# A change to a kernel

A Trainium2 kernel in raw Bass. Each change is traced through the code before it is run; then its result is given, and at the end why.

## The inputs

From the reference program:

~~~python
D_MODEL = 1024
BATCH = 1
SEQ = 512
DEPTH = 2
HEAD_DIM = 64
EPS = 1e-6
NEG_INF = -1e30
A_HEADS = 8
A_BRANCHES = ((128, 1), (512, 4), (2048, 16))
T5_BUCKETS = 32
T5_MAX_DIST = 1024
B_HEADS = 8
B_Q_RANK = 768
B_KV_RANK = 256
B_NOPE = 64
B_ROPE = 32
B_V = 64
ROPE_BASE = 10000.0
ATTN_BLOCK = 128
C_GROUPS = 8
C_GROUP_W = 64
C_CHUNK = 128
C_WIDTH = C_GROUPS * C_GROUP_W
D_HEADS = 8
GRID_W = 64
NA_ROWS = 8
NA_COLS = 16
FFN_HIDDEN = -(-8 * D_MODEL // (3 * 256)) * 256
A_WIDTH = A_HEADS * HEAD_DIM
D_WIDTH = D_HEADS * HEAD_DIM
EVEN_IN = 3 * A_WIDTH + B_Q_RANK + B_KV_RANK + B_ROPE
EVEN_MIX = A_WIDTH + B_HEADS * B_V
ODD_IN = 2 * C_WIDTH + 3 * D_WIDTH
ODD_MIX = C_WIDTH + D_WIDTH
N_EVEN = (DEPTH + 1) // 2
N_ODD = DEPTH // 2
DEPTH_2 = 1
HEAD_SIZE = 64
D_RWKV = D_MODEL
N_HEADS_RWKV = D_RWKV // HEAD_SIZE
DECAY_RANK = 64
AAA_RANK = 64
GATE_RANK = 128
VRES_RANK = 32
D_CONV = D_MODEL
CONV_WIDTH = 31
D_FF = 4 * D_MODEL
RMS_EPS = 1e-6
LN_EPS = 1e-5
DEPTH_3 = 1
def setup_inputs(seed=0):
    out = dict(first_inputs(seed))
    for name, value in second_inputs(seed + 1).items():
        if name != "x":
            out[name + "_2"] = value
    for name, value in third_inputs(seed + 2).items():
        if name != "x":
            out[name + "_3"] = value
    return out
def setup_inputs(seed=0):
    import zlib
    import numpy as np
    out = dict(_drawn_inputs(seed))
    spreads = {}
    factors = {'w_decay_up_2': 5.265,
     'k_k_2': 2.712,
     'gn_gain_2': 4.637,
     'gn_bias_2': 8.0,
     'conv_b_2': 8.0,
     'conv_ln_gain_2': 4.426,
     'conv_ln_bias_2': 8.0,
     'rel_bias_3': 6.65,
     'norm_mix_g_3': 3.576,
     'm_conv_w_3': 3.237,
     'm_conv_b_3': 200.0,
     'm_norm_g_3': 27.861,
     'da_lambda_3': 8.0,
     'da_norm_g_3': 25.915,
     'norm_ffn_g_3': 4.461,
     'ffn_conv_b_3': 4.79,
     'norm_ple_g_3': 200.0,
     'w_ple_gate_3': 28.744,
     'norm_final_g_3': 24.369,
     'p_3': 8.0,
     'w_ple_3': 8.0}
    for name, (base, spread) in spreads.items():
        noise = np.random.default_rng([zlib.crc32(name.encode()), seed]).standard_normal(out[name].shape)
        drawn = base * np.exp(spread * noise) if base else spread * noise
        out[name] = __import__('jax').numpy.asarray(drawn.astype(out[name].dtype))
    for name, factor in factors.items():
        out[name] = (out[name] * factor).astype(out[name].dtype)
    return out
~~~

## The kernel

This version passes the check below. Parts that the changes do not touch are left out, as marked.

~~~python
import math
from contextlib import ExitStack
import numpy as np
import concourse.bass as bass
from concourse import mybir
F32 = mybir.dt.float32
F32R = mybir.dt.float32r
ACT = mybir.ActivationFunctionType
ALU = mybir.AluOpType
AX = mybir.AxisListType.X
P = 128
S = 512
ST = S // P
D = 1024
DT = D // P
# ... lines 16 to 23 left out
NEG = -1e30
# ... lines 25 to 30 left out
        self.sem = ctx.enter_context(nc.semaphore(name))
        self.step, self.credit = step, credit
        self.base = credit * step
    def done(self, n):
        return (n + 1) * self.step + self.base
    def freed(self, n, depth):
        return (n + 1 - depth) * self.step + self.base
    def advance(self, n):
        self.base += n * self.step
# ... lines 40 to 50 left out
def constants():
# ... lines 52 to 57 left out
    out["c_logtimes"] = np.tile(np.where(times > 0, np.log(np.maximum(times, 1)), NEG).astype(f), (8, 1))
    out["c_causal_d"] = np.tile(np.where(d <= 0, 0, NEG).astype(f), (8, 1))
# ... lines 60 to 71 left out
    sq = [i == j, np.ones((P, P), bool), i + j == P - 1, same,
# ... lines 73 to 86 left out
NTOP = 4
# ... lines 88 to 98 left out
def build(nc, a, out, scratch, stop=None):
    top = ExitStack()
    with top:
        counts = []
        def sem(name, step=1, credit=0):
# ... lines 104 to 117 left out
        dve_took = sem("dve_took")
        act_half = sem("act_half")
        dve_half = sem("dve_half")
        loaded = sem("loaded", 16)
        vecs_here = sem("vecs_here", 16)
        bands_here = sem("bands_here", 16)
        padded = sem("padded", 16)
# ... lines 125 to 130 left out
        tail_sq = sem("tail_sq")
        tail_hi = sem("tail_hi")
        tail_sum = sem("tail_sum")
# ... lines 134 to 137 left out
        turned = sem("turned")
# ... lines 139 to 158 left out
        mq = {n: sem("mq_" + n, 16 if n == "table" else 1) for n in ("table", "sq", "sum", "lo", "stat", "root", "ready", "kpe")}
# ... lines 160 to 162 left out
        en = {n: sem("en_" + n) for n in ("turned", "p_t", "ple", "rounded", "cut", "stat", "root", "scaled", "sg", "sig", "xdone", "sq", "sum", "y", "col", "rcol",
                                          "out_act", "out_dve")}
        mx = {n: sem("mx_" + n, 16 if n in ("spilled", "back") else 1) for n in ("both", "stat", "root", "shaped", "hi", "lo", "rounded", "cut", "act", "dve", "glu", "prod", "own", "zsum", "mean",
# ... lines 166 to 184 left out
        sqsum, r_row = work[:, 2, :], work[:, 3, :]
        r_col = sb(top, "r_col", [P, ST])
        squares = sb(top, "squares", [P, NTOP, P])
# ... lines 188 to 193 left out
        bank = [top.enter_context(nc.psum_tensor(f"bank{i}", [P, S], F32)) for i in range(8)]
# ... lines 195 to 207 left out
        def plain(w, kt, c0, cols, k0=0):
# ... lines 209 to 214 left out
        def paired(w, n, width, second, c0=0):
# ... lines 216 to 224 left out
        def run_ahead(sp, g, used, between=None):
# ... lines 226 to 233 left out
        def tail_on_act(act, n, gain, both=None):
            act.wait_ge(dve_took.sem, dve_took.done(n))
            if n >= 3:
                act.wait_ge(tail_sum.sem, tail_sum.done(n - 3))
            if both:
                act.activation(work[:, n % 2, :] if n else both["one"], x[:, n, :], ACT.Square)
                act.activation(both["tmp"][n % 2] if n else sqsum, x[:, n, :], ACT.Square, scale=both["gain"](n)).then_inc(tail_sq.sem, 1)
            else:
                act.activation(work[:, n % 2, :] if n else sqsum, x[:, n, :], ACT.Square).then_inc(tail_sq.sem, 1)
            if gain:
                act.activation(h_hi[:, n, :], x[:, n, :], ACT.Copy, scale=gain(n)).then_inc(tail_hi.sem, 1)
        def tail_on_dve(dve, n, gain):
            dve.wait_ge(tail_hi.sem, tail_hi.done(n))
            dve.scalar_tensor_tensor(h_cut[:, n, :], x[:, n, :], gain(n), h_hi[:, n, :].bitcast(F32), ALU.mult, ALU.subtract)
        def tail_on_pool(pool, both=None):
            pool.wait_ge(tail_sq.sem, tail_sq.done(0))
            for n in range(1, DT):
                pool.wait_ge(tail_sq.sem, tail_sq.done(n))
                if both:
                    pool.tensor_tensor(both["one"], both["one"], work[:, n % 2, :], ALU.add)
                pool.tensor_tensor(sqsum, sqsum, both["tmp"][n % 2] if both else work[:, n % 2, :], ALU.add)
                pool.drain().then_inc(tail_sum.sem, 1)
        def tail_over(gain):
            tail_sq.advance(DT)
            tail_sum.advance(DT - 1)
            if gain:
                tail_hi.advance(DT)
        def root_on_act(act, eps_col=0):
            act.wait_ge(summed.sem, summed.done(0))
            act.activation(r_row, bank[7][:], ACT.Sqrt, bias=eps[:, eps_col:eps_col + 1], scale=1.0 / D)
            act.activation(r_col[:], bank[6][:, 0:ST], ACT.Sqrt, bias=eps[:, eps_col:eps_col + 1], scale=1.0 / D).then_inc(rooted.sem, 1)
        def sums_on_pe(pe, joined=False):
            if joined:
                pe.wait_ge(joined_sums.sem, joined_sums.done(0))
            nc.tensor.matmul(bank[7][:], ones, sqsum, start=True, stop=True)
            for t in range(ST):
                last = nc.tensor.matmul(bank[6][:, t:t + 1], sqsum[:, t * P:(t + 1) * P], ones[:, 0:1], start=True, stop=True)
            last.then_inc(summed.sem, 1)
        def project(g, lo, hi=None, src=None, cut_here=(), scalar=None, vector=None, kts=None, group=1, tiles=None, mode="ch", cols=None,
# ... lines 273 to 279 stand in the diff
            nxt = plan[g["at"] + 1] if g["at"] + 1 < len(plan) and g.get("ahead", True) else None
            cut_next = split and nxt is not None and nxt["split"] and not nxt["fresh"]
            if cut_next:
                nxt["precut"] = True
            fresh = split and not g.get("precut")
            cut_here = list(cut_here)
            kts = kts or (lambda j: (0, len(lo)))
# ... lines 287 to 295 left out
            for t, f, ms in ((act_took, scalar, scalar_tiles), (dve_took, vector, vector_tiles)):
# ... lines 297 to 311 left out
            def here(dve, j, i=None):
                slot = slot_of(j)
                dve.wait_ge(weights_here[slot].sem, weights_here[slot].done(g["dmas"] * (j // 2 + 1) - 1) + (0 if i is None else i * (16 * g["dmas"])))
            def pe_slab(pe, j, i=None):
# ... lines 316 to 333 left out
                for m, size in enumerate(sizes):
                    ps = bank[half[j] * 4 + m]
                    if rms and i is None and j == 1 and m == 2:
                        pe.wait_ge(rooted.sem, rooted.done(0))
                    if pe_wait:
                        pe_wait(pe, j, m)
                    order = k_order or range(nk)
                    for k in order:
# ... lines 342 to 344 left out
                        if mode_of(j) == "ch":
                            to, wc, ac = ps[0:size, :], slice(off, off + size), slice(0, None)
                        else:
                            to, wc, ac = ps[:, 0:width], slice(0, width), slice(m * P, (m + 1) * P)
                        if split:
                            parts = [(w_hi[:, k, wc], hi[k0 + k][:, ac]), (w_hi[:, k, wc], lo[k0 + k][:, ac]), (w[:, k, wc], hi[k0 + k][:, ac])]
                        else:
                            parts = [(w[:, k, wc], lo[k0 + k][:, ac])]
                        for q, (p_w, p_a) in enumerate(parts):
                            lhs, rhs = (p_w, p_a) if mode_of(j) == "ch" else (p_a, p_w)
# ... lines 355 to 361 stand in the diff
                if not final[j] or len(tiles(j)) < 3:
                    if at_two:
                        at_two()
                    at_two = None
                if not final[j]:
                    return
                add = 0 if i is None else i
                jj = j if i is None else i * 2 + j
                n_own = up_to[j]
                for m in range(len(tiles(j))):
                    if at_two and m == 2:
                        at_two()
                    if m in ms(j):
                        eng.wait_ge(tile_done.sem, tile_done.done(cum[j] + m) + add * 8)
                        ps = bank[half[j] * 4 + m]
                        last = f(eng, jj, m, ps, n_own if i is None else i * up_to[2] + n_own, j % 2)
                        if last is not None:
                            last.then_inc(t.sem, 1)
                        if tail and t is dve_took and n_own > 0:
                            tail_on_dve(eng, n_own - 1, tail)
# ... lines 382 to 416 left out
            def round_first(act):
                if fresh:
                    here(act, 0)
                    for part in slab_halves():
                        act.activation(ring_hi[:, s0, part], ring[:, s0, part], ACT.Copy).then_inc(rounded.sem, 1)
                for k in cut_here:
                    if outer and k >= 16:
                        act.wait_ge(tile_done.sem, tile_done.done(cum[2 * (k // 8 - 1)] - 1))
                    act.activation(hi[k], src[k], ACT.Copy).then_inc(rounded.sem, 1)
            def cut_tiles(dve, j):
                if j < n:
                    k0, nk = kts(j)
                    for k in range(k0, k0 + nk):
                        if k in cut_here and first_of[k] == j:
                            dve.wait_ge(rounded.sem, rounded.done(skip + cut_here.index(k)))
                            dve.tensor_tensor(lo[k], src[k], hi[k].bitcast(F32), ALU.subtract).then_inc(cut_acts.sem, 1)
# ... lines 433 to 437 left out
            def cut_and_take(dve):
# ... lines 439 to 443 left out
                if join is not None:
                    dve.scalar_tensor_tensor(sqsum, join, EPS, sqsum, ALU.mult, ALU.add).then_inc(joined_sums.sem, 1)
                if fresh:
                    for q, part in enumerate(slab_halves()):
                        dve.wait_ge(rounded.sem, rounded.done(q))
                        last = dve.tensor_tensor(ring_cut[:, s0, part], ring[:, s0, part], ring_hi[:, s0, part].bitcast(F32), ALU.subtract)
                    last.then_inc(cut.sem, 1)
# ... lines 451 to 456 stand in the diff
                    dve_first(dve)
                take(0)
                if dve_second:
                    dve_second(dve)
                if looped:
                    with dve.Fori(0, pairs) as i:
# ... lines 463 to 466 left out
                for j in range(2 + 2 * pairs if looped else 2, n):
# ... lines 468 to 470 left out
                    if dve_body:
                        dve_body(dve, j)
# ... lines 473 to 477 left out
                if tail:
                    tail_on_dve(dve, DT - 1, tail)
# ... lines 480 to 503 left out
            with nc.Block() as block:
# ... lines 505 to 548 left out
                if tail or pool_body or pool_tail:
                    @block.gpsimd
                    def _(pool):
                        if pool_body:
                            if rms:
                                pool.wait_ge(scaled.sem, scaled.done(0))
                            over_slabs(pool, lambda e, j, i=None: pool_body(e, j if i is None else i * 2 + j))
# ... lines 556 to 562 left out
            if split:
                rounded.advance(skip + len(cut_here))
                cut.advance(n)
                cut_acts.advance(len(cut_here))
            if rms:
                summed.advance(1)
                rooted.advance(1)
# ... lines 570 to 575 stand in the diff
                t.advance(up_to[n])
        def norm(src, n, gain, dst, eps_col=0, shift=None, tail=None):
            sq, root = h_hi_f, r_row
            with nc.Block() as block:
                @block.scalar
                def _(act):
                    for k in range(n):
                        act.activation(sq[:, k, :], src[:, k, :], ACT.Square).then_inc(squared.sem, 1)
# ... lines 584 to 590 left out
                def _(pe):
                    for k in range(n):
                        pe.wait_ge(squared.sem, squared.done(k))
                        last = nc.tensor.matmul(bank[0][:], ones, sq[:, k, :], start=k == 0, stop=k == n - 1)
                    last.then_inc(summed.sem, 1)
                @block.vector
                def _(dve):
# ... lines 598 to 600 left out
                    for k in range(n):
# ... lines 602 to 605 left out
                        if tail:
                            last.then_inc(dve_took.sem, 1)
# ... lines 608 to 621 left out
        def tok_to_ch(src, tiles, take, extra_act=None):
            with nc.Block() as block:
                @block.tensor
                def _(pe):
                    for k in range(tiles):
                        if k >= 4:
                            pe.wait_ge(dve_took.sem, dve_took.done(k - 4))
                        for t in range(ST):
                            last = nc.tensor.transpose(bank[k % 4][:, t * P:(t + 1) * P], src[:, t, k * P:(k + 1) * P], ident)
                        last.then_inc(turned.sem, 1)
                @block.vector
                def _(dve):
                    for k in range(tiles):
                        dve.wait_ge(turned.sem, turned.done(k))
                        take(dve, k, bank[k % 4]).then_inc(dve_took.sem, 1)
# ... lines 637 to 640 left out
        def load_stage(*pairs):
            with nc.Block() as block:
                @block.sync
                def _(sp):
                    for dst, src in pairs:
                        sp.dma_start(dst, src).then_inc(loaded.sem, 16)
# ... lines 647 to 674 left out
        def attention(pairs, rows, q_of, k_of, scale, v_of, vdim, store, band=None, ops=None, causal=False, wide=None, at=h, beneath=None, each_pair=None, act_extra=None, dve_extra=None):
            U, AHEAD = 8, 2
            with ExitStack() as ctx:
# ... lines 678 to 696 left out
                with nc.Block() as block:
# ... lines 698 to 732 left out
                    def _(dve):
# ... lines 734 to 742 left out
                        def peak(i, u):
# ... lines 744 to 750 left out
                            else:
                                dve.tensor_reduce(negmax[:, b:b + 1], sc_ps[u % 4][:], AX, ALU.max, negate=True).then_inc(maxed.sem, 1)
# ... lines 753 to 777 left out
                    def _(act):
                        def expo(i, u):
# ... lines 780 to 782 left out
                            act.activation(probs[:, u % 4, 0:keys(u)], biased[:, b, 0:keys(u)] if band is not None else sc_ps[u % 4][:], ACT.Exp,
                                           bias=negmax[:, b:b + 1], scale=1.0 if band is None else -1.0, accum_out=den[:, u:u + 1]).then_inc(exped.sem, 1)
# ... lines 785 to 821 left out
        def ev_words(c, cols=512):
# ... lines 823 to 831 left out
        def split_k(w, chunks, cols=1024):
# ... lines 833 to 876 left out
        def ple_words(sp, slot):
            return [sp.dma_start(slot[:, 0:ST * 256].rearrange("p (t c) -> p t c", t=ST), a["p_3"].rearrange("(t p) c -> p t c", p=P)),
                    sp.dma_start(slot[:, ST * 256:ST * 256 + 2 * D].rearrange("p (k c) -> p k c", k=2), a["w_ple_3"].rearrange("(k p) c -> p k c", p=P))]
# ... lines 880 to 886 left out
        def toeplitz_rows(band, table, hd):
            return band[:, hd, :], bass.AP(tensor=table.tensor, offset=hd * P * (2 * S - 1), ap=[[1, P], [1, BAND]])
        lay0 = ExitStack()
        q_a, q_a_cut = sb_both(lay0, "q_a", [P, 4, S])
        k_a_, v_a, v_b = (sb(lay0, n_, [P, 4, S]) for n_ in ("k_a0", "v_a", "v_b"))
        c_qkv, c_qkv_cut = sb_both(lay0, "c_qkv", [P, 8, S])
        c_hi_f, c_hi = sb_both(lay0, "c_hi", [P, 8, S])
        o_tok = c_hi_f[:, 0:4, :]
        q_b, k_b = h[0:96, :, :], h_hi_f[0:96, :, :]
# ... lines 896 to 916 stand in the diff
                    sp.dma_start(rpb[:, 48:79], a["od_rpb"].rearrange("h r c -> (h r) c")).then_inc(grid_stored.sem, 16)
                    sp.wait_ge(dve_half.sem, dve_half.done(3))
                    sp.dma_start(tab_a[:, 0, :], toep[:, 0, 0:2 * S - 1]).then_inc(rows_stored.sem, 16)
                    sp.dma_start(tab_d[:, 0, :], toep[0:4, 1, 0:2 * S - 1]).then_inc(stored.sem, 16)
                    sp.wait_ge(grid_stored.sem, grid_stored.done(0))
# ... lines 922 to 986 stand in the diff
            consts_made.advance(1)
            turned.advance(DT + 4)
            dve_took.advance(DT)
            dve_half.advance(4)
        def cut_beneath(g, tiles):
            slot = g["s0"]
            halves = [slice(0, SLAB // 2), slice(SLAB // 2, SLAB)]
            def on_act(act, i, u):
                if i == 2 and 2 <= u < 6:
                    src, lo, hi = tiles[u - 2]
                    act.activation(hi, src, ACT.Copy).then_inc(early_hi.sem, 1)
# ... lines 998 to 1002 left out
            def on_dve(dve, i, u):
                if i == 2 and 3 <= u < 7:
                    src, lo, hi = tiles[u - 3]
                    dve.wait_ge(early_hi.sem, early_hi.done(u - 3))
                    dve.tensor_tensor(lo, src, hi.bitcast(F32), ALU.subtract)
                if i == 3 and u in (2, 4):
                    part = halves[u // 2 - 1]
                    dve.wait_ge(early_hi.sem, early_hi.done(3 + u // 2))
                    last = dve.tensor_tensor(ring_cut[:, slot, part], ring[:, slot, part], ring_hi[:, slot, part].bitcast(F32), ALU.subtract)
# ... lines 1012 to 1021 left out
        def upright(band, heads, here, ops, add=None, raw=None):
# ... lines 1023 to 1025 left out
            with nc.Block() as block:
# ... lines 1027 to 1039 left out
                def _(dve):
                    for c in range(0, n, 2):
                        to, ps = write(dve, c)
                        if add is None:
                            dve.tensor_copy(to, ps).then_inc(dve_took.sem, 1)
                        else:
                            dve.tensor_tensor(*(v.rearrange("p (a c) -> p a c", c=64) for v in (to, ps)),
                                              add[:].unsqueeze(1).broadcast_to([P, width // 64, 64]), ALU.add).then_inc(dve_took.sem, 1)
# ... lines 1048 to 1065 left out
        def ending(gain):
# ... lines 1067 to 1083 left out
            with ExitStack() as ctx:
                p_t, ple, sg, otok = sb(ctx, "p_t", [P, 2, S]), sb(ctx, "ple", [P, DT, S]), sb(ctx, "sg3", [P, DT, S]), sb(ctx, "otok", [P, ST, D])
                sq_last = work[:, 0, :]
                with nc.Block() as block:
# ... lines 1088 to 1097 left out
                    def _(pe):
# ... lines 1099 to 1102 left out
                        for k in P_TILES:
                            for t in range(ST):
                                last = nc.tensor.transpose(tile_of(k)[:, t * P:(t + 1) * P], p_tok[:, t, k * P:(k + 1) * P], ident)
                            last.then_inc(en["turned"].sem, 1)
                        nc.tensor.matmul(bank[6][:], ones, sqsum, start=True, stop=True).then_inc(en["stat"].sem, 1)
# ... lines 1108 to 1147 left out
                    def _(act):
# ... lines 1149 to 1154 left out
                        act.activation(r_row, bank[6][:], ACT.Sqrt, bias=eps[:, 0:1], scale=1.0 / D).then_inc(en["root"].sem, 1)
# ... lines 1156 to 1158 left out
                        def after(n):
# ... lines 1160 to 1165 left out
                            act.activation(sq_last if n == DT - 1 else work[:, n % 2, :] if n else sqsum, x[:, n, :], ACT.Square).then_inc(en["sq"].sem, 1)
# ... lines 1167 to 1175 left out
                        act.activation(r_col[:], bank[7][:, 0:ST], ACT.Sqrt, bias=eps[:, 0:1], scale=1.0 / D).then_inc(en["rcol"].sem, 1)
# ... lines 1177 to 1222 left out
        def heads_to_channels(t, ss, factor, take, first=None, then=None):
            with nc.Block() as block:
# ... lines 1225 to 1237 left out
                def _(dve):
# ... lines 1239 to 1246 left out
                    for k in (0, 2):
# ... lines 1248 to 1250 left out
                        last.then_inc(dve_half.sem, 1)
                    for k in range(4):
                        dve.wait_ge(turned.sem, turned.done(k))
# ... lines 1254 to 1257 left out
                def _(pe):
                    for k in range(4):
# ... lines 1260 to 1263 left out
                        last.then_inc(turned.sem, 1)
# ... lines 1265 to 1411 left out
        def rwkv(rkv, a_t, ld, gate):
# ... lines 1413 to 1419 left out
            with ExitStack() as ctx:
# ... lines 1421 to 1442 left out
                heads = [slice(0, 64), slice(64, 128)]
# ... lines 1444 to 1478 left out
                with nc.Block() as block:
                    @block.tensor
                    def _(pe):
# ... lines 1482 to 1508 left out
                        def turned(to, src):
# ... lines 1510 to 1592 left out
                    def _(dve):
# ... lines 1594 to 1640 left out
                        for T in range(TURNS + 1):
# ... lines 1642 to 1702 left out
                            if not new:
                                def split_half(n):
                                    dve.wait_ge(early_hi.sem, early_hi.done(n))
                                    part = halves[n]
# ... lines 1707 to 1903 left out
        def mixing_front(z, gl, rkv, lo, keep, r_final, ld, a_t):
# ... lines 1905 to 1958 left out
            with nc.Block() as block:
# ... lines 1960 to 2024 left out
                        act.activation(tmp[k % 2] if k else total, z[:, k, :], ACT.Square).then_inc(mx["sq"].sem, 1)
# ... lines 2026 to 2076 left out
                def _(dve):
# ... lines 2078 to 2119 left out
                    for k in range(DT + 1):
                        if k < DT:
                            dve.scalar_tensor_tensor(h[:, k, :], x[:, k, :], gain_fm[:, k:k + 1], r_both, ALU.mult, ALU.mult).then_inc(mx["shaped"].sem, 1)
                        if k > 0:
                            until(dve, "hi", k - 1)
                            dve.scalar_tensor_tensor(h_cut[:, k - 1, :], h[:, k - 1, :], mod[:, k - 1:k], h_hi[:, k - 1, :].bitcast(F32),
                                                     ALU.add, ALU.subtract).then_inc(mx["lo"].sem, 1)
# ... lines 2127 to 2131 left out
                    for k in range(DT):
                        dve.scalar_tensor_tensor(x[:, k, :], x[:, k, :], vec("final1", k), r_final, ALU.mult, ALU.mult).then_inc(mx["xr"].sem, 1)
                    for q, (sl, m, kind, t) in enumerate(tiles):
                        ps = bank[q % BANKS]
                        if sl == NS:
# ... lines 2137 to 2141 left out
                            if kind == "g":
                                tile_here(dve, q)
                                until(dve, "act", act_of[first[NS - 1] + 3])
                                dve.tensor_tensor(gl[:, t, :], gl[:, t, :], ps[:], ALU.mult).then_inc(mx["dve"].sem, 1)
# ... lines 2146 to 2150 left out
                        if kind == "glu" and m >= 2:
                            n = 2 * t + m - 2
                            until(dve, "act", act_of[q])
                            dve.tensor_tensor(gl[:, n, :], bank[(q - 2) % BANKS][:], gl[:, n, :], ALU.mult).then_inc(mx["dve"].sem, 1)
                            ready.append(n)
                            spare[0] -= COST["glu"]
                        elif kind in ("rkv", "lo"):
# ... lines 2158 to 2163 left out
                            dve.scalar_tensor_tensor(to, ps[:], keep[:, n:n + 1], to, ALU.mult, ALU.add).then_inc(mx["dve"].sem, 1)
                            if kind == "lo" and m == 1:
                                dve.drain().then_inc(mx["lo_in"].sem, 1)
# ... lines 2167 to 2172 left out
                        if q == MEAN_AT - 1:
# ... lines 2174 to 2178 left out
                            last.then_inc(mx["zsum"].sem, 1)
                            until(dve, "mean", 0)
                            for k in range(DT):
                                dve.tensor_tensor(z[:, k, :], z[:, k, :], row, ALU.subtract).then_inc(mx["centered"].sem, 1)
# ... lines 2183 to 2186 left out
                def _(pool):
# ... lines 2188 to 2193 left out
                    pool.drain().then_inc(mx["partsum"].sem, 1)
                    until(pool, "sq", 0)
                    for k in range(1, DT):
                        until(pool, "sq", k)
                        pool.tensor_tensor(total, total, tmp[k % 2], ALU.add)
                        pool.drain().then_inc(mx["sqsum"].sem, 1)
# ... lines 2200 to 2207 left out
        def gated_ffn(g_gu, g_down, tail, with_modulation=False):
            with ExitStack() as ctx:
# ... lines 2210 to 2216 left out
                def silu(act, j):
                    for m in range(2):
                        act.wait_ge(dve_took.sem, dve_took.done(j * 4 + m))
# ... lines 2220 to 2224 left out
                early = cut_early(hidden, hidden_cut, hidden_hi, lambda act: act.wait_ge(dve_took.sem, dve_took.done(15)))
# ... lines 2226 to 2259 left out
                project(g_gu, hcut, hhi, rms=True, vector=gate_and_mul, act_body=gu_act, pool_body=gu_pool, early=early,
                        sp_body=gu_sp, pe_body=gu_pe, pe_wait=gu_pe_wait, dve_body=gu_dve, sp_last=lambda sp: fetch(sp, GU - 2))
# ... lines 2262 to 2286 left out
                def both_squares(act):
                    for n in range(DT):
                        act.wait_ge(dve_took.sem, dve_took.done(n))
# ... lines 2290 to 2292 left out
                        act.activation(ada_w[:, n % 2, :] if n else sum_fx, x[:, n, :], ACT.Square, scale=vec("final1", n)).then_inc(both_sq.sem, 1)
# ... lines 2294 to 2300 left out
                down_background(g_down, hidden, hidden_cut, hidden_hi,
                                dict(sp_body=down_sp, act_body=down_act, pool_body=down_pool, pe_body=down_pe, pe_wait=down_pe_wait, dve_body=down_dve,
# ... lines 2303 to 2309 left out
        with lay0:
            with ExitStack() as ctx:
# ... lines 2312 to 2318 left out
                def swapped_columns(dve, j, words):
# ... lines 2320 to 2352 left out
                def c_on_act(act, j):
                    if j in (1, 2):
                        for k in range(4 * j - 4, 4 * j):
                            act.wait_ge(dve_took.sem, dve_took.done(k))
# ... lines 2357 to 2359 left out
                            act.activation(ssq[:, k // 6, :] if k in (0, 6) else work[:, k % 2, :], c_qkv[:, k, :], ACT.Square).then_inc(mq["sq"].sem, 1)
# ... lines 2361 to 2368 left out
                def c_on_pool(pool, j):
# ... lines 2370 to 2374 left out
                def c_on_dve(dve, j):
                    if j in (2, 3):
                        for k in range(4 * j - 8, 4 * j - 4):
                            until(dve, "sq", k)
                            dve.scalar_tensor_tensor(c_qkv_cut[:, k, :], c_qkv[:, k, :], c_gain(k), c_hi[:, k, :].bitcast(F32), ALU.mult, ALU.subtract).then_inc(mq["lo"].sem, 1)
# ... lines 2380 to 2404 left out
                def roots_read(pe, j, m):
                    if j == 6 and m == 1:
                        until(pe, "root", 0)
                def rows_gone(eng):
                    eng.wait_ge(rows_stored.sem, rows_stored.done(0))
                    eng.wait_ge(stored.sem, stored.done(1))
                def table_here(sp, j):
# ... lines 2412 to 2422 stand in the diff
                    mq[name].advance(n)
            def to_o_tok(dve, i, u, ps, r):
                return dve.tensor_scalar(o_tok[:, u // 2, (i * 2 + u % 2) * HD:(i * 2 + u % 2 + 1) * HD], ps[:, 0:HD], r, None, ALU.mult)
            def bands_in(sp):
                for hd in range(8):
                    sp.dma_start(*toeplitz_rows(band_raw, tab_a, hd)).then_inc(bands_a.sem, 16)
# ... lines 2429 to 2431 left out
            attention(4, 96, lambda i: q_b[:, 2 * i:2 * i + 2, :], lambda i: k_b[:, 2 * i:2 * i + 2, :], 96 ** -0.5,
                      lambda i, u, t: v_b[:, t, (i * 2 + u % 2) * HD:(i * 2 + u % 2 + 1) * HD], HD, to_o_tok, wide=(q_b_hi, k_b_hi, h_cut, h_hi), at=c_qkv,
                      beneath=bands_in)
            tok_to_ch(o_tok, 4, lambda dve, k, ps: dve.tensor_copy(c_hi_f[:, 4 + k, :], ps[:]))
# ... lines 2436 to 2440 left out
            cut_act, cut_dve, cut_over = cut_beneath(g_ev_out, [(c_hi_f[:, k, :], c_hi[:, k, :], c_qkv_cut[:, k, :]) for k in range(4, 8)])
# ... lines 2442 to 2447 left out
            project(g_ev_out, [b[:, k, :] for b, n in ((q_a_cut, 0), (c_hi, 4)) for k in range(n, n + 4)], [c_qkv_cut[:, k, :] for k in range(8)],
                    src=[b[:, k, :] for b, n in ((q_a, 0), (c_hi_f, 4)) for k in range(n, n + 4)],
                    cut_here=range(4), k_order=[4, 5, 6, 7, 0, 1, 2, 3], vector=add_to_x, tail=lambda k: vec("norm_ffn0", k))
        gated_ffn(g_gu0, g_down0, lambda k: vec("norm_mix1", k))
        with ExitStack() as lay1:
# ... lines 2453 to 2460 left out
            with ExitStack() as ctx:
# ... lines 2462 to 2521 left out
                def mix_and_turn(pe):
                    pe.wait_ge(dve_took.sem, dve_took.done(7))
# ... lines 2524 to 2530 left out
                    for k in range(4):
                        for t in range(ST):
                            last = nc.tensor.transpose(bank[k][:, t * P:(t + 1) * P], o_tok[:, t, k * P:(k + 1) * P], ident)
                        last.then_inc(mg["turned"].sem, 1)
# ... lines 2535 to 2548 left out
                project(g_od_in, hcut, hhi, rms=True, scalar=keep_od, scalar_tiles=lambda j: () if j in (2, 3) else (0, 1, 2, 3),
                        vector=lambda dve, j, m, ps, n, s: dve.tensor_tensor((q_d, k_d)[j - 2][:, m, :], ps[:], r_row, ALU.mult),
                        vector_tiles=lambda j: (0, 1, 2, 3) if j in (2, 3) else (), mode=lambda j: "ch" if j in (2, 3) else "tok", cols=lambda j: 512,
                        sp_body=words_here, sp_last=lambda sp: bands_of(sp, early_heads), sp_end=late_bands, pe_body=turn_weights, pe_wait=weights_taken,
                        act_body=gating_on_act, dve_body=gating_on_dve, pe_tail=mix_and_turn, dve_tail=gate, act_tail=turned_out)
# ... lines 2554 to 2574 left out
        with ExitStack() as blk2:
            with ExitStack() as lay2:
# ... lines 2577 to 2586 left out
                def x_back(sp, j):
                    if j == 1:
                        for k in range(DT):
                            sp.dma_start(x[:, k, :], spill(k)).then_inc(mx["back"].sem, 16)
                def add_modulated(dve, j, m, ps, n, s):
                    if n == 0:
                        dve.wait_ge(mx["back"].sem, mx["back"].done(DT - 1))
                    return dve.scalar_tensor_tensor(x[:, n, :], ps[:], mod[:, 16 + n:17 + n], x[:, n, :], ALU.mult, ALU.add)
                project(g_out2, [rkv_cut[:, k, :] for k in range(DT)] + [z_cut[:, k, :] for k in range(DT)], [rkv_cut[:, DT + k, :] for k in range(2 * DT)],
                        src=[rkv[:, k, :] for k in range(DT)] + [z[:, k, :] for k in range(DT)], cut_here=range(2 * DT), kts=g_out2["kts"], group=2,
# ... lines 2597 to 2617 left out
        with ExitStack() as lay3:
            (hm, hm_cut), (hd_t, hd_cut) = sb_both(lay3, "hm", [P, MH, S]), sb_both(lay3, "hd", [P, MH, S])
            r_keep = sb(lay3, "r_keep", [P, S])
            with ExitStack() as mid:
# ... lines 2622 to 2624 left out
                with ExitStack() as ctx:
# ... lines 2626 to 2658 left out
                    def prepare_on_act(act, j):
# ... lines 2660 to 2671 left out
                        if j == 5:
                            act.wait_ge(dve_took.sem, dve_took.done(11))
# ... lines 2674 to 2841 left out
            project(g_gates3, hcut + [b[:, k, :] for b in (hm_cut, hd_cut) for k in range(4)], hhi + [branch_hi[:, k, :] for k in range(DT)],
                    src=[None] * DT + branches, cut_here=range(DT, 2 * DT), kts=g_gates3["kts"], vector=gate_or_join, act_body=gate3, dve_body=final_x)
# ... lines 2844 to 2929 left out
~~~

## The check

Each version is built for the chip and then run in the instruction-level simulator with its race detector on. The run must end, and the outputs must be finite and agree with the reference within bounds. A version can fail by a data race, a semaphore race, a deadlock, NaN or inf, wrong values, a read of memory that it has not written, or a refusal by the build. The simulator fills memory that was never written with NaN and refuses most reads of bytes that still belong to an earlier tile.

## Change 1, to the kernel above

~~~diff
--- before.py
+++ after.py
@@ -273,7 +273,7 @@
                     looped=False, scalar_tiles=(0, 1, 2, 3), vector_tiles=(0, 1, 2, 3), outer=False, rms=False, tail=None, act_body=None,
                     pool_body=None, early=None, late_from=DT, sp_body=None, pe_body=None, pe_wait=None, dve_body=None, sp_last=None,
                     act_tail=None, pool_tail=None, join=None, both=None, dve_first=None, dve_second=None, slab_pre=None, pe_tail=None, dve_tail=None,
-                    sp_end=None, k_order=None):
+                    sp_end=None, k_order=None, add_squares=None):
             split = hi is not None
             assert split == g["split"]
             n, s0 = g["n"], g["s0"]
@@ -355,7 +355,9 @@
                             last = nc.tensor.matmul(to, lhs, rhs, start=st and q == 0, stop=sp_ and q == len(parts) - 1)
                     off += size
                     last.then_inc(tile_done.sem, 1)
-                    if rms and i is None and j == 0 and m == 1:
+                    if rms and i is None and j == 0 and m == (2 if add_squares else 1):
+                        if add_squares:
+                            pe.wait_ge(tail_sum.sem, tail_sum.done(0))
                         sums_on_pe(pe, join is not None)
             def taker(eng, taking, j, i=None, at_two=None):
                 t, f, ms, up_to = taking
@@ -451,6 +453,8 @@
                 cut_tiles(dve, 0)
                 cut_slab(dve, 1)
                 cut_tiles(dve, 1)
+                if add_squares:
+                    add_squares(dve)
                 if rms:
                     reciprocals(dve)
                 if dve_first:
@@ -570,6 +574,8 @@
                 scaled.advance(1)
             if join is not None:
                 joined_sums.advance(1)
+            if add_squares:
+                tail_sum.advance(1)
             if tail:
                 tail_over(tail)
             for t, _, _, up_to in takers:
@@ -896,21 +902,27 @@
         band_raw = ring[:].rearrange("p s c -> p (s c)")[:, 0:8 * BAND].rearrange("p (h j) -> p h j", h=8)
         band_a = pool_words[:, 0:8 * BAND].rearrange("p (h j) -> p h j", h=8)
         with ExitStack() as ctx:
-            xtok = h[:].rearrange("p k s -> p (k s)").rearrange("p (t d) -> p t d", t=ST)
+            xtok = c_qkv[:].rearrange("p k s -> p (k s)").rearrange("p (t d) -> p t d", t=ST)
             flat_of = lambda t: t[:].rearrange("p k s -> p (k s)")
             onehot = flat_of(k_a_)[0:32, :].rearrange("p (n c) -> p n c", n=2)
             mask8, toep = (flat_of(t)[0:8, :].rearrange("p (n c) -> p n c", n=2) for t in (v_a, v_b))
             rpb, table = q_a[0:120, 0, 0:127], q_a[0:32, 1, 0:16]
             gain0 = lambda k: vec("norm_mix0", k)
-            sq = [c_hi_f[:, k, :] for k in range(DT)]
             halves = [slice(0, SLAB // 2), slice(SLAB // 2, SLAB)]
             with nc.Block() as block:
                 @block.sync
                 def _(sp):
-                    for dst, src in ((xtok, a["x"].rearrange("(t p) d -> p t d", p=P)),
-                                     (squares[:], a["c_squares"][:, 0:NTOP * P].rearrange("p (n q) -> p n q", n=NTOP))):
+                    half_x = [slice(0, D // 2), slice(D // 2, D)]
+                    x_of = lambda part: a["x"][:, part].rearrange("(t p) d -> p t d", p=P)
+                    for dst, src in ((squares[:], a["c_squares"][:, 0:NTOP * P].rearrange("p (n q) -> p n q", n=NTOP)),
+                                     (xtok[:, :, half_x[0]], x_of(half_x[0]))):
                         sp.dma_start(dst, src).then_inc(loaded.sem, 16)
                     sp.dma_start(vecs[:], a["vecs"]).then_inc(vecs_here.sem, 16)
+                    sp.dma_start(xtok[:, :, half_x[1]], x_of(half_x[1])).then_inc(mx["back"].sem, 16)
+                    for dst, src in ((table[:, 0:8], a["t5_bias"]), (table[:, 8:12], a["rel_bias_3"]),
+                                     (onehot[:, 0, :], a["c_onehot_a"]), (onehot[:, 1, :], a["c_onehot_d"]),
+                                     (mask8[:, 0, :], a["c_logtimes"]), (mask8[:, 1, :], a["c_causal_d"])):
+                        sp.dma_start(dst, src).then_inc(padded.sem, 16)
                     for j in range(2):
                         issue(sp, g_ev_in, j, (0, j))
                     sp.wait_ge(consts_made.sem, consts_made.done(0))
@@ -922,65 +934,59 @@
                     sp.dma_start(grid_rows.rearrange("h (r c) -> (h r) c", c=127), rpb).then_inc(stored.sem, 16)
                 @block.tensor
                 def _(pe):
-                    pe.wait_ge(padded.sem, padded.done(5))
-                    for n, (c0, heads) in enumerate(((0, 8), (0, 8), (8, 4), (8, 4))):
-                        nc.tensor.matmul(bank[4 + n][0:heads, :], table[:, c0:c0 + heads], onehot[:, n // 2, n % 2 * S:n % 2 * S + S],
-                                         start=True, stop=True).then_inc(turned.sem, 1)
                     pe.wait_ge(loaded.sem, loaded.done(1))
                     for k in range(DT):
-                        if k >= 4:
-                            pe.wait_ge(dve_half.sem, dve_half.done(k - 4))
+                        if k == 4:
+                            pe.wait_ge(mx["back"].sem, mx["back"].done(0))
                         for t in range(ST):
                             last = nc.tensor.transpose(bank[k][:, t * P:(t + 1) * P], xtok[:, t, k * P:(k + 1) * P], ident)
                         last.then_inc(turned.sem, 1)
+                    pe.wait_ge(padded.sem, padded.done(5))
+                    for n, (c0, heads) in enumerate(((0, 8), (0, 8), (8, 4), (8, 4))):
+                        pe.wait_ge(dve_took.sem, dve_took.done(n))
+                        nc.tensor.matmul(bank[n][0:heads, :], table[:, c0:c0 + heads], onehot[:, n // 2, n % 2 * S:n % 2 * S + S],
+                                         start=True, stop=True).then_inc(turned.sem, 1)
                 @block.vector
                 def _(dve):
-                    dve.wait_ge(padded.sem, padded.done(5))
+                    dve.wait_ge(vecs_here.sem, vecs_here.done(0))
+                    for k in range(DT):
+                        dve.wait_ge(turned.sem, turned.done(k))
+                        dve.tensor_copy(x[:, k, :], bank[k][:]).then_inc(dve_took.sem, 1)
+                        if k >= 2:
+                            tail_on_dve(dve, k - 2, gain0)
+                    for k in (DT - 2, DT - 1):
+                        tail_on_dve(dve, k, gain0)
                     for n, heads in enumerate((8, 8, 4, 4)):
-                        dve.wait_ge(turned.sem, turned.done(n))
+                        dve.wait_ge(turned.sem, turned.done(DT + n))
                         cols = slice(n % 2 * S, n % 2 * S + S)
-                        dve.tensor_tensor(toep[0:heads, n // 2, cols], bank[4 + n][0:heads, :], mask8[0:heads, n // 2, cols],
+                        dve.tensor_tensor(toep[0:heads, n // 2, cols], bank[n][0:heads, :], mask8[0:heads, n // 2, cols],
                                           ALU.add).then_inc(dve_half.sem, 1)
-                    for k in range(DT):
-                        dve.wait_ge(turned.sem, turned.done(4 + k))
-                        dve.tensor_copy(x[:, k, :], bank[k][:]).then_inc(dve_took.sem, 1)
-                    dve.wait_ge(vecs_here.sem, vecs_here.done(0))
-                    dve.drain()
-                    for k in range(DT):
-                        tail_on_dve(dve, k, gain0)
                     for n, part in enumerate(halves):
                         dve.wait_ge(early_hi.sem, early_hi.done(n))
                         last = dve.tensor_tensor(ring_cut[:, 0, part], ring[:, 0, part], ring_hi[:, 0, part].bitcast(F32), ALU.subtract)
                     last.then_inc(cut.sem, 1)
                 @block.scalar
                 def _(act):
-                    for dst, src in ((table[:, 0:8], a["t5_bias"]), (table[:, 8:12], a["rel_bias_3"]),
-                                     (onehot[:, 0, :], a["c_onehot_a"]), (onehot[:, 1, :], a["c_onehot_d"]),
-                                     (mask8[:, 0, :], a["c_logtimes"]), (mask8[:, 1, :], a["c_causal_d"])):
-                        act.dma_start(dst, src).then_inc(padded.sem, 16)
                     act.wait_ge(vecs_here.sem, vecs_here.done(0))
                     for k in range(DT):
                         act.wait_ge(dve_took.sem, dve_took.done(k))
                         act.activation(h_hi[:, k, :], x[:, k, :], ACT.Copy, scale=gain0(k)).then_inc(tail_hi.sem, 1)
+                    for k in range(DT):
+                        act.activation(c_hi_f[:, k, :], x[:, k, :], ACT.Square)
                     act.wait_ge(weights_here[0].sem, weights_here[0].done(g_ev_in["dmas"] - 1))
                     for part in halves:
                         act.activation(ring_hi[:, 0, part], ring[:, 0, part], ACT.Copy).then_inc(early_hi.sem, 1)
-                    for k in range(DT):
-                        act.activation(sq[k], x[:, k, :], ACT.Square).then_inc(tail_sq.sem, 1)
                 @block.gpsimd
                 def _(pool):
                     for c, v in enumerate((EPS, LN_EPS, GN_EPS, EPS * EPS)):
                         pool.memset(eps[:, c:c + 1], v)
                     pool.memset(rpb, 0.0).then_inc(consts_made.sem, 1)
-                    for k in range(1, DT):
-                        pool.wait_ge(tail_sq.sem, tail_sq.done(k))
-                        pool.tensor_tensor(sqsum, sqsum if k > 1 else sq[0], sq[k], ALU.add)
-                        pool.drain().then_inc(tail_sum.sem, 1)
             assert g_ev_in["s0"] == 0
             g_ev_in["precut"] = True
-            tail_over(gain0)
+            tail_hi.advance(DT)
             early_hi.advance(2)
             loaded.advance(2)
+            mx["back"].advance(1)
             vecs_here.advance(1)
             padded.advance(6)
             grid_stored.advance(1)
@@ -2412,11 +2418,14 @@
                     if j == 1:
                         rows_gone(sp)
                         sp.dma_start(cs[:], a["c_turn"]).then_inc(mq["table"].sem, 16)
+                def sum_squares(dve):
+                    dve.tensor_reduce(sqsum, c_hi_f[:].rearrange("p k s -> p s k"), AX, ALU.add)
+                    dve.drain().then_inc(tail_sum.sem, 1)
                 project(g_ev_in, hcut + [c_qkv_cut[:, k, :] for k in range(DT)], hhi + [c_hi[:, k, :] for k in range(DT)], rms=True, kts=g_ev_in["kts"],
                         vector=take_ev, vector_tiles=lambda j: () if j in (5, 8) else (0, 1, 2, 3), scalar=keep_v,
                         scalar_tiles=lambda j: (0, 1, 2, 3) if j in (5, 8) else (), tiles=lambda j: [64] if j == 4 else [P] * 4,
                         mode=lambda j: "tok" if j in (5, 8) else "ch", cols=lambda j: 64 if j == 4 else 512, sp_body=table_here, pe_body=c_on_pe,
-                        pe_wait=roots_read, act_body=c_on_act, dve_body=c_on_dve, pool_body=c_on_pool, slab_pre=swapped_columns)
+                        pe_wait=roots_read, act_body=c_on_act, dve_body=c_on_dve, pool_body=c_on_pool, slab_pre=swapped_columns, add_squares=sum_squares)
                 rows_stored.advance(1)
                 stored.advance(2)
                 for name, n in dict(table=1, sq=DT, sum=6, lo=DT, stat=1, root=1, ready=1, kpe=1).items():
~~~

### Trace

1. Hunks in order.
 - `project` gains `add_squares=None`.
 - The PE sums move from j 0, m 1 to j 0, m 2 when it is given, after a wait on `tail_sum`. Banks 6 and 7, `sqsum`.
 - DVE calls `add_squares` after `cut_tiles(dve, 1)` and before `reciprocals`.
 - `tail_sum.advance(1)` at the end of such a project.
 - Setup: `xtok` moves from `h` to `c_qkv`. `x` comes in two column halves (`loaded`, `mx["back"]`). The table loads move from the ACT queue to SP (`padded`).
 - Setup PE: transposes first into banks 0-7, then the four table matmuls into banks 0-3.
 - Setup DVE: copies interleaved with `tail_on_dve`, then the `toep` adds. A `drain` and the wait on `padded` go.
 - Setup ACT: squares go to `c_hi_f` earlier, with no increment. Pool loses its adding loop.
 - Advances: `tail_hi` by 8 alone, `mx["back"]` by 1.
 - `sum_squares`: `tensor_reduce` of `c_hi_f` into `sqsum`, then a drain that increments `tail_sum`.

2. Loads. `loaded` gets `squares` and the first half of `x`, 16 each. PE waits `loaded.done(1)` = 32, which needs both in full. A DMA counts as landed only at its whole 16, and 32 from two DMAs cannot be reached with either short. `mx["back"].done(0)` = 16 guards the second half. Tiles k 0..3 read columns 0..511, and k 4 reads 512..639 after the wait; k 5..7 follow on the same queue. `xtok` as [P, 4, 1024] fits the 8 x 512 words of `c_qkv`. No printed line of this block writes `c_qkv` otherwise.

3. Is `mx["back"]` left consistent? One increment of 16 is made and `advance(1)` adds 16 to its base. The later `mx["back"].done(DT - 1)` therefore asks for 16 + 128, which eight DMAs bring. Consistent.

4. PSUM in setup. The transposes write banks 0..7 once each, so dropping `dve_half.done(k - 4)` reuses nothing. The matmul n = 0 writes `bank[0]` after `dve_took.done(0)` = 1, which is the copy of bank 0; n = 3 waits for 4, the copy of bank 3. DVE reads `bank[n]` after `turned.done(DT + n)`: 9 for n 0, 12 for n 3. PE makes 8 + 4 increments, matching `turned.advance(DT + 4)`. Other DVE copies at that time use banks 4..7. No two engines meet on a bank.

5. Can PE and DVE block one another? DVE at k 2 calls `tail_on_dve(dve, 0)`, needing `tail_hi` 1, which ACT gives after `dve_took` 1, already made. At k 7 it needs `tail_hi` 6 after `dve_took` 6. PE needs at most `dve_took` 4 for its matmuls and none for its transposes. DVE reaches `toep` after `tail_on_dve(7)`, which ACT serves after `dve_took` 8. No cycle.

6. The removed `dve.drain()`: does `tail_on_dve` read `x` too soon after the same engine's copy? It waits `tail_hi.done(n)`, made by ACT after `dve_took.done(n)`, an increment on the copy's completion. The Trainium skill's Vector page says a same-engine read after a write needs a semaphore; that chain supplies it. `gain0` needs `vecs`, waited for first on DVE and ACT alike.

7. The removed DVE wait on `padded`: `mask8` is read after `turned.done(DT + n)`, and PE makes that only after `padded.done(5)` = 96, six DMAs. The order is transitive. `table` sits in `q_a[0:32, 1, ...]` and the memset `rpb` in `q_a[0:120, 0, ...]`, so the loads and the memset do not overlap. `onehot` is in `k_a_`, `mask8` in `v_a` and `toep` in `v_b`.

8. `h_cut` was the alias of the old `xtok`; writing it early would once have destroyed unread columns. With `xtok` in `c_qkv`, h_cut tile 0 may be written while PE still transposes tile 4. The move makes this legal.

9. Squares. ACT writes all eight tiles of `c_hi_f` after its loop that waited `dve_took.done(7)`, so each `x` tile is ready. No increment sits on them, so who orders the reduce? ACT then issues the two `early_hi` activations, and DVE waits `early_hi.done(1)` in the same block, before it ends. ACT's queue is strict FIFO, and the increment on a later ACT completion covers them, as `root_on_act` does with `r_row` before `r_col`. All 8 x 512 words are written before the read.

10. The reduce. Input `p s k` is [128, 512, 8] with steps 1 and 512 in fp32, output `work[:, 2, :]` of 512 fp32 in SBUF; the reduced axis is in the free dimension. Partitions stay in dim 0. Legal for VectorE, at 1x rate. The sum equals the former Pool sum up to rounding.

11. Completion: `dve.drain().then_inc(tail_sum.sem, 1)`; the Trainium skill's PSUM page says drain waits until the engine is idle. PE waits `tail_sum.done(0)` = 1. Setup no longer increments `tail_sum` or `tail_sq`, and `tail_over(gain0)` is gone, so the bases stay at 0. Project then advances `tail_sum` by 1. Counts agree, and later Pool increments fall in later blocks.

12. Does ACT overwrite `c_hi` before the reduce? `c_on_act` waits `dve_took.done(k)` of this project before touching tile k. Those increments come from `take(0)` or later, after the reduce and its drain on the same DVE queue. `take_ev` into `c_qkv` also follows the setup block's transposes, whose results DVE has waited for.

13. Deadlock in project. PE at j 0, m 2 waits for DVE, which first runs `cut_slab(dve, 1)`. `root_on_act` needs PE's `summed`. A cycle would exist only if `cut_slab(dve, 1)` needed ACT work that ACT runs after `root_on_act`. The ACT body is left out; the printed lines do not show that order. PE reads slab 1 at j 1 and waits for `rooted` only at j 1, m 2, which suits cutting it first. Slab 0 was cut in setup, so tiles m 0..2 of j 0 need nothing from DVE.

14. Sums write banks 7 and 6. With j 0 on banks 0..3 these are free; the next user, j 1 with m 2, waits `rooted.done(0)`. `reciprocals` follows the reduce on DVE and needs `rooted`, which follows `summed`. `tiles(0)` has four entries, so m 2 exists and the sums are issued.

15. Weighing. Every printed count and buffer closes. The riskiest new access is the DVE read of `c_hi_f`, closed by `early_hi.done(1)` before it and by `dve_took.done(k)` after it. What remains is ACT's hidden order around `root_on_act`, which could only give a hang. A pass is the forecast.

Verdict before the run: it passes the check (chance of passing: 84 in 100).

### Result

The version passed the check. It also gave the right result on a Trainium2 chip.

## Why change 1 passed

A near version failed with a data race:

~~~text
RaceCondition: Single-core race (core 0)
WRITE(h_cut_72) without proper synchronization with prior op READ(h_73) which is PE instruction #13, but this WRITE is only synchronized with PE instructions through #12.
Prior Instruction I-140 :  PE Matmult out=[dt.float32@bank3_set:[[512, 128], [1, 128]]] in=[dt.float32@squares_82_set:[[512, 128], [1, 128]], dt.float32@h_73_set+384:[[4096, 128], [1, 128]]] start_tensor_calc=True stop_tensor_calc=True is_transpose=True tile_size=(128, 128) tile_position=(0, 0) 
[cut]
~~~

From that version to this one:

~~~diff
--- before.py
+++ after.py
@@ -903,5 +903,5 @@
         band_a = pool_words[:, 0:8 * BAND].rearrange("p (h j) -> p h j", h=8)
         with ExitStack() as ctx:
-            xtok = h[:].rearrange("p k s -> p (k s)").rearrange("p (t d) -> p t d", t=ST)
+            xtok = c_qkv[:].rearrange("p k s -> p (k s)").rearrange("p (t d) -> p t d", t=ST)
             flat_of = lambda t: t[:].rearrange("p k s -> p (k s)")
             onehot = flat_of(k_a_)[0:32, :].rearrange("p (n c) -> p n c", n=2)
~~~

The easiest place to break is the early cut of the activations. DVE now calls `tail_on_dve(dve, k - 2, gain0)` inside its copy loop, so `h_cut[:, 0, :]` is written when DVE has waited only `turned.done(2)`: three groups of four transposes, PE instructions #1 to #12. The kernel before the change kept `xtok` in `h`, but waited for all eight transposed tiles before its first `tail_on_dve`.

The near version kept `xtok` in `h` with the early cut. Its message pairs WRITE(`h_cut_72`) with READ(`h_73`) by PE instruction #13, synchronized only through #12. That transpose writes bank 3 and reads `h_73` from +384: k = 3, t = 0, columns 384 to 511. These are words 384 to 511 of the first 512, the range that `h_cut` tile 0 overwrites. The definition of `h_cut` is left out, but the message shows the two sharing bytes.

The single differing line, `xtok = c_qkv[:]...`, removes the overlap: PE reads `c_qkv`, DVE writes `h_cut`, and no printed line of the setup block writes `c_qkv` except the two loads of `x`. The deciding rule comes from the message: an overwrite must be ordered after every earlier read of the same bytes, and a wait on tile 2 does not order tile 3's transpose.

The trace in hindsight. The forecast was right. Step 8 decided it: the early `h_cut` write is legal only because `xtok` moved. Its alias of `h_cut` and `h` was not printed; the near run's message confirms it.

Step 4 is false at "Other DVE copies at that time use banks 4..7". Matmul n = 0 needs only `dve_took.done(0)` = 1, so DVE may still be copying banks 1 to 7; for n = 3 the range is 4 to 7. The bank being written is still never the one being copied.

Step 9 takes completion order from ACT's strict FIFO queue. Steps 12, 13 and 14 rest partly on left-out lines: `c_on_act`'s writes, the ACT order and `half`. The pass settles step 13's doubt for this program: it did not hang.

To carry over. When a write is moved ahead into a loop whose producer still reads a staging buffer, check whether the destination shares bytes with that buffer, and count exactly which reads the nearest wait covers.
